# A change to a kernel

A Trainium2 kernel in Tile for eight cores. Each change is traced through the code before it is run; then its result is given, and at the end why.

## The inputs

From the reference program:

~~~python
D_MODEL = 1024
BATCH = 1
SEQ = 1024
DEPTH = 1
CHUNK = 64
N_META = 16
Q_BLOCK = 128
D_MIX = D_MODEL
FOX_HEADS = 8
FOX_HEAD_DIM = 64
FOX_WIDTH = FOX_HEADS * FOX_HEAD_DIM
HG_HEADS = 4
HG_EXPAND = 128
HG_HEAD_V = (D_MIX - FOX_WIDTH) // HG_HEADS
HG_K = HG_HEADS * HG_EXPAND
HG_V = HG_HEADS * HG_HEAD_V
D_FF = -(-8 * D_MODEL // (3 * 256)) * 256
EPS = 1e-6
MASK_VALUE = -1e30
LOG_F_MIN = -30.0
IN_SIZES = (FOX_WIDTH, FOX_WIDTH, FOX_WIDTH, FOX_HEADS, HG_K, HG_K, HG_V, HG_V)
IN_COLS = sum(IN_SIZES)
kernel_name = "hymba_fox_hgrn2_hybrid_trunk"
_drawn_inputs = setup_float32
def setup_float32(seed: int = 0) -> dict:
    key = jax.random.key(0)
    ks = jax.random.split(key, 14)
    nrm = lambda k, shape, s: jax.random.normal(k, shape, jnp.float32) * s
    return {
        "x": nrm(ks[0], (BATCH, SEQ, D_MODEL), 1.0),
        "meta": nrm(ks[1], (N_META, D_MODEL), 1.0),
        "norm_mix_w": 1.0 + nrm(ks[2], (DEPTH, D_MODEL), 0.02),
        "w_in": nrm(ks[3], (DEPTH, D_MODEL, IN_COLS), D_MODEL ** -0.5),
        "fox_f_bias": 2.0 + nrm(ks[4], (DEPTH, FOX_HEADS), 0.5),
        "hgrn_lb_raw": nrm(ks[5], (DEPTH, HG_K), 1.0),
        "hgrn_norm_w": 1.0 + nrm(ks[6], (DEPTH, HG_HEAD_V), 0.02),
        "w_out": nrm(ks[7], (DEPTH, D_MIX, D_MODEL), D_MIX ** -0.5),
        "norm_ffn_w": 1.0 + nrm(ks[8], (DEPTH, D_MODEL), 0.02),
        "w_ffn_gate": nrm(ks[9], (DEPTH, D_MODEL, D_FF), D_MODEL ** -0.5),
        "w_ffn_up": nrm(ks[10], (DEPTH, D_MODEL, D_FF), D_MODEL ** -0.5),
        "w_ffn_down": nrm(ks[11], (DEPTH, D_FF, D_MODEL), D_FF ** -0.5),
        "norm_final_w": 1.0 + nrm(ks[12], (D_MODEL,), 0.02),
    }
def setup_float32(seed=0):
    import zlib
    import numpy as np
    out = dict(_drawn_inputs(seed))
    spreads = {}
    factors = {'meta': 3.198,
     'norm_mix_w': 3.728,
     'hgrn_norm_w': 6.38,
     'norm_ffn_w': 12.284,
     'norm_final_w': 8.34}
    for name, (base, spread) in spreads.items():
        noise = np.random.default_rng([zlib.crc32(name.encode()), seed]).standard_normal(out[name].shape)
        drawn = base * np.exp(spread * noise) if base else spread * noise
        out[name] = __import__('jax').numpy.asarray(drawn.astype(out[name].dtype))
    for name, factor in factors.items():
        out[name] = (out[name] * factor).astype(out[name].dtype)
    return out
def setup_inputs():
    return {k: jnp.asarray(v).astype(jnp.bfloat16) for k, v in setup_float32(0).items()}
~~~

## The kernel

This version passes the check below. Parts that the changes do not touch are left out, as marked.

~~~python
import numpy as np
import ml_dtypes
from contextlib import ExitStack
import concourse.bass as bass
from concourse import mybir
from concourse.kernels.custom_comms import mesh
from concourse.replica_groups import CoreAddress, get_dma_mask_from_physical, logical_to_physical_core_id
F32 = mybir.dt.float32
BF = mybir.dt.bfloat16
U16 = mybir.dt.uint16
ALU = mybir.AluOpType
ACT = mybir.ActivationFunctionType
AX = mybir.AxisListType.X
GROUPS = [list(range(8))]
L = 1024
M = 16
T = L + M
D = 1024
DT = 8
FF = 2816
FT = 22
EPS = 1e-6
def input_shard_spec():
    return {}
# ... lines 25 to 43 left out
def kernel(tc, ins, outs):
    nc = tc.nc
    x, meta, out = ins["x"], ins["meta"], outs[0]
    w_in, w_out = ins["w_in"], ins["w_out"]
    wg, wu, wd = ins["w_ffn_gate"], ins["w_ffn_up"], ins["w_ffn_down"]
    PE, DVE, SC, PO, SP = nc.tensor, nc.vector, nc.scalar, nc.gpsimd, nc.sync
    cb_np, cf_np, cm_np = _consts()
# ... lines 51 to 54 left out
    with es:
# ... lines 56 to 58 left out
        BANKS = {"pr": 2, "s": 2, "sm": 1, "acc": 2, "oh": 1}
        def bank(tag, shape=None, dt=F32):
            return pspool.tile([128, 512] if shape is None else shape, dt, name="b_" + tag, tag=tag, bufs=BANKS[tag])
        cb = const.tile([128, 512], BF, name="cb")
        cf = const.tile([128, 393], F32, name="cf")
        cm = const.tile([128, 512], U16, name="cm")
# ... lines 65 to 70 left out
        xin = [phx.tile([128, D], BF, name=f"xin{i}") for i in range(8)]
        xm = phx.tile([16, D], BF, name="xm")
        nw8 = const.tile([8, 128], BF, name="nw8")
        def load_x(i):
            SP.dma_start(out=xin[i][:], in_=x[0, i * 128:(i + 1) * 128, :])
        load_x(0)
        SP.dma_start(out=cb[:, 0:128], in_=cb_d[:, 0:128])
        SP.dma_start(out=xm[:], in_=meta[:, :])
        load_x(1)
        load_x(2)
        SP.dma_start(out=nw8[:], in_=ins["norm_mix_w"][0, :].rearrange("(t p) -> t p", p=128))
# ... lines 82 to 85 left out
        nwm = const.tile([128, DT], BF, name="nwm")
        fb_b = const.tile([128, 1], BF, name="fb_b")
        hnw_b = const.tile([128, 1], BF, name="hnw_b")
        hnw = const.tile([128, 1], F32, name="hnw")
        nf8 = const.tile([8, 128], BF, name="nf8")
        nfT = const.tile([128, DT], F32, name="nfT")
        nn8 = const.tile([8, 128], BF, name="nn8")
        nnT = const.tile([128, DT], F32, name="nnT")
        c_one = const.tile([128, 1], F32, name="c_one")
        c_eps = const.tile([128, 1], F32, name="c_eps")
        c_mh = const.tile([128, 1], F32, name="c_mh")
# ... lines 97 to 99 left out
        c_40 = const.tile([128, 1], F32, name="c_40")
        DVE.memset(c_40[:], 40.0)
        warm = const.tile([128, 512], BF, name="warm")
# ... lines 103 to 108 left out
        xT = ph1.tile([128, DT, T], BF, name="xT")
        wview = lambda c, n: w_in[0, :, bass.ds(c, n)].rearrange("(t p) c -> p t c", p=128)
        w_vf = ph1.tile([128, DT, 72], BF, name="w_vf")
        w_qk, w_hf, w_hi, w_hq, w_hg = (ph1.tile([128, DT, 128], BF, name=n) for n in ("w_qk", "w_hf", "w_hi", "w_hq", "w_hg"))
        SP.dma_start(out=w_vf[:, :, 0:64], in_=wview(pid * 64 + 1024, 64))
        SP.dma_start(out=w_vf[:, :, 64:72], in_=wview(1536, 8))
        for i in range(4, 8):
            load_x(i)
        SP.dma_start(out=w_hf[:], in_=wview(hh * 128 + 2056, 128))
        SP.dma_start(out=fb_b[:], in_=ins["fox_f_bias"][0:1, bass.ds(pid, 1)].partition_broadcast(128))
        SP.dma_start(out=w_qk[:, :, 0:64], in_=wview(pid * 64, 64))
        SP.dma_start(out=w_qk[:, :, 64:128], in_=wview(pid * 64 + 512, 64))
        SP.dma_start(out=cf[:], in_=cf_d[:, :])
        SP.dma_start(out=cb[:, 128:512], in_=cb_d[:, 128:512])
        SP.dma_start(out=w_hi[:], in_=wview(hh * 128 + 2568, 128))
        SP.dma_start(out=w_hq[:], in_=wview(hh * 128 + 1544, 128))
        SP.dma_start(out=w_hg[:], in_=wview(hh * 128 + 3080, 128))
        SP.dma_start(out=cm[:], in_=cm_d[:, :])
        SP.dma_start(out=hnw_b[:], in_=ins["hgrn_norm_w"][0, :].unsqueeze(1))
        SP.dma_start(out=nf8[:], in_=ins["norm_ffn_w"][0, :].rearrange("(t p) -> t p", p=128))
        SP.dma_start(out=nn8[:], in_=ins["norm_final_w"][:].rearrange("(t p) -> t p", p=128))
        wof = keep.tile([128, 4, D], BF, name="wof", tag="wof")
        woh = keep.tile([128, 4, D], BF, name="woh")
        xown = keep.tile([128, D], BF, name="xown")
        FC = [(i * 512, min(512, FF - i * 512)) for i in range(6)]
        wg_t, wu_t = [], []
        def after(dma, ins):
            tc.add_manual_dep(dma.ins, ins.ins.name, mybir.DependencyInfo(mybir.DependencyClass.Sync, mybir.DependencyReason.DATA), reason="load order")
        def load_gu(pool, i, gates=(None, None)):
            o, n = FC[i]
            for nm, src, lst, gate in (("wg", wg, wg_t, gates[0]), ("wu", wu, wu_t, gates[1])):
                a = pool.tile([128, DT, n], BF, name=f"{nm}{i}", tag=f"{nm}{i}")
                dma = SP.dma_start(out=a[:], in_=src[0, :, o:o + n].rearrange("(t p) c -> p t c", p=128))
                if gate is not None:
                    after(dma, gate)
                lst.append(a)
        SP.dma_start(out=wof[:], in_=w_out[0, 0:512, :].rearrange("(h p) c -> p h c", p=128))
        SP.dma_start(out=woh[:], in_=w_out[0, 512:1024, :].rearrange("(h p) c -> p h c", p=128))
        SP.dma_start(out=xown[:], in_=x[0, bass.ds(pid * 128, 128), :])
        load_gu(keep, 0)
        wg_t.append(keep.tile([128, DT, 512], BF, name="wg1", tag="wg1"))
        wu_t.append(keep.tile([128, DT, 512], BF, name="wu1", tag="wu1"))
        gu_view = lambda w_, i: w_[0, :, i * 512:(i + 1) * 512].rearrange("(t p) c -> p t c", p=128)
        qa = ph2.tile([128, T], BF, name="qa")
        ka = ph2.tile([128, T], BF, name="ka")
        va = ph2.tile([128, 9, 65], BF, name="va")
        c3 = ph2.tile([128, 9, 128], BF, name="c3")
        one_w = ph2.tile([128, 512], F32, name="one_w")
        Ac = ph2.tile([128, 4, 128], BF, name="Ac")
        ho = keep.tile([128, 8, 128], BF, name="ho")
        DVE.memset(ka[64:96, :], 0.0)
        PO.memset(ka[96:128, :], 1.0)
        PO.memset(qa[64:96, :], 1.0)
        DVE.memset(qa[96:128, :], 0.0)
        PO.memset(c3[:], 0.0)
        PO.memset(one_w[:], 1.0)
        PO.memset(va[:, :, 64:65], 1.0)
        PO.memset(Ac[:], 0.0)
        PO.memset(ho[:], 0.0)
        ss = const.tile([128, 9], F32, name="ss")
        rstd = const.tile([128, 9], F32, name="rstd")
        DVE.memset(ss[:], 1.0)
        sq = phx.tile([128, D], BF, name="sq")
        def fold(eng, w_, n):
            return eng.tensor_tensor(out=w_[:, :, 0:n], in0=w_[:, :, 0:n], in1=nwm[:].unsqueeze(2).to_broadcast([128, DT, n]), op=ALU.mult)
        wp = bank("oh")
        def keep_warm(n):
            PE.matmul(wp[:, 0:8], lhsT=warm[:, 0:128], rhs=warm[:, bass.ds(half * 4, 8)], start=True, stop=True)
            for _ in range(n):
                PE.matmul(wp[:], lhsT=warm[:, 0:128], rhs=warm[:], start=True, stop=True)
        E_ = mybir.EngineType
        HN = 528
        own = bass.ds(half * 512, 512)
        own4 = bass.ds(half * 4, 4)
        f32t = lambda name, *sh: ph2.tile([128, *sh], F32, name=name)
        bft = lambda name, *sh: ph2.tile([128, *sh], BF, name=name)
        ch = lambda a, c: a.rearrange("p (n c) -> p n c", c=c)
        rsx = f32t("rsx", T)
        ffz, t9, lfz, lsum = (f32t(n, 9) for n in ("ffz", "t9", "lfz", "lsum"))
# ... lines 188 to 192 left out
        def spread(dst, blocks, n):
            for j, b in enumerate(blocks):
                for r_ in (rh, rlo):
                    PE.matmul(dst[:, j * 128:j * 128 + n], lhsT=r_[:, b:b + 1].to_broadcast([128, 128]), rhs=ident[:, 0:n], start=r_ is rh, stop=r_ is rlo)
        def gram_ss(i):
            pgm = bank("sm")
            for d in range(DT):
                PE.matmul(pgm[:, 0:128], lhsT=xT[:, d, i * 128:(i + 1) * 128], rhs=xT[:, d, i * 128:(i + 1) * 128], start=d == 0, stop=d == DT - 1)
            return pgm
        def gram_diag(i, pgm):
            sqd = phx.tile([128, 128], BF, name="sqd")
            DVE.scalar_tensor_tensor(out=sqd[:], in0=pgm[:, 0:128], scalar=1.0 / D, in1=ident, op0=ALU.mult, op1=ALU.mult, accum_out=ss[:, i:i + 1])
        pvv = [bank("s") for _ in range(2)]
        def vf(b):
            n = 128 if b < 8 else 16
            o = (b % 5) * 80
            for d in range(DT):
                PE.matmul(pvv[b // 5][0:n, o:o + 72], lhsT=xT[:, d, b * 128:b * 128 + n], rhs=w_vf[:, d, :], start=d == 0, stop=d == DT - 1)
        vfs = {4: (0,), 5: (8,), 6: (1,), 7: (2, 3, 4, 5, 6)}
        for k, i in enumerate((0, 8, 1, 2, 3, 4, 5, 6, 7)):
            src = xin[i] if i < 8 else xm
            n = 128 if i < 8 else 16
            tp = bank("acc" if k % 2 else "pr", [128, DT, 128], BF)
            for d in range(DT):
                PE.transpose(tp[:, d, 0:n], src[:, d * 128:(d + 1) * 128], ident[0:n, 0:n])
# ... lines 218 to 224 left out
            if i == 3:
                sq2 = phx.tile([128, D], BF, name="sq2")
# ... lines 227 to 229 left out
            if i == 1:
                pnw = bank("sm", [128, DT], BF)
                PE.transpose(pnw[:], nw8[:], ident[0:8, 0:8])
                DVE.tensor_copy(out=nwm[:], in_=pnw[:])
                fold(PO, w_vf, 72)
                for w_ in (w_qk, w_hi, w_hq, w_hg):
                    fold(PO, w_, 128)
        vf(7)
        SC.activation(out=rstd[:], in_=ss[:], func=ACT.Ln, bias=c_eps[:])
# ... lines 239 to 241 left out
        for nm, l_ in (("wg", wg_t), ("wu", wu_t)):
            l_.append(ph3x.tile([128, DT, 512], BF, name=nm + "2"))
        wg_t.append(ph3x.tile([128, DT, 512], BF, name="wg3"))
        fold(DVE, w_hf, 128)
        rh, rlo = bft("rh", 9), bft("rlo", 9)
        DVE.tensor_copy(out=rh[:], in_=rstd[:])
        DVE.tensor_tensor(out=rlo[:], in0=rstd[:], in1=rh[:], op=ALU.subtract)
        rst4 = f32t("rst4", 4)
        def proj(ps, w_, cols, ds_=range(DT)):
            for d in ds_:
                PE.matmul(ps, lhsT=w_[:, d, :], rhs=xT[:, d, cols], start=d == 0, stop=d == DT - 1)
        px = [bank("acc"), bank("acc"), bank("oh")]
        spread(px[0], range(4), 128)
        spread(px[1], range(4, 8), 128)
# ... lines 256 to 258 left out
        for (g0, g1, n), v in zip(vgrp, pvv):
            o = (g0 + 1) % 9
            DVE.tensor_tensor(out=ffz[0:n, o:o + g1 - g0], in0=v[:, :, bass.ds(64 + pid, 1)].squeeze(2), in1=rstd[0:n, g0:g1], op=ALU.mult)
        DVE.tensor_scalar(out=ffz[:], in0=ffz[:], scalar1=fb_b[:], scalar2=None, op0=ALU.add)
        DVE.scalar_tensor_tensor(out=t9[:], in0=ffz[:], scalar=-1.0, in1=ffz[:], op0=ALU.mult, op1=ALU.min)
        SC.activation(out=t9[:], in_=t9[:], func=ACT.Exp)
# ... lines 265 to 268 left out
        DVE.tensor_copy(out=rst4[:], in_=rstd[:, own4])
        for (g0, g1, n), v in zip(vgrp, pvv):
            DVE.tensor_tensor(out=va[0:n, g0:g1, 0:64], in0=v[:, :, 0:64], in1=rstd[0:n, g0:g1].unsqueeze(2).to_broadcast([n, g1 - g0, 64]), op=ALU.mult)
        for n, cs in ((128, slice(1, 9)), (16, slice(0, 1))):
            DVE.scalar_tensor_tensor(out=lfz[0:n, cs], in0=ffz[0:n, cs], scalar=0.0, in1=t9[0:n, cs], op0=ALU.min, op1=ALU.subtract)
        DVE.tensor_tensor_scan(out=lsum[:], data0=one_w[:, 0:9], data1=lfz[:], initial=0.0, op0=ALU.mult, op1=ALU.add)
        z_f, L_f, bcs = f32t("z_f", HN), f32t("L_f", HN), f32t("bcs", HN)
        pf1, pf2 = bank("pr"), bank("sm")
        proj(pf1[:], w_hf, own)
        proj(pf2[:, 0:16], w_hf, slice(L, T))
        DVE.tensor_tensor(out=z_f[:, 0:512], in0=pf1[:], in1=rsx[:, own], op=ALU.mult)
        DVE.tensor_tensor(out=z_f[:, 512:528], in0=pf2[:, 0:16], in1=rsx[:, L:T], op=ALU.mult)
        DVE.tensor_scalar(out=z_f[:], in0=z_f[:], scalar1=-30.0, scalar2=None, op0=ALU.max)
        SC.activation(out=L_f[:], in_=z_f[:], func=ACT.Exp, scale=-1.0)
        SC.activation(out=L_f[:], in_=L_f[:], func=ACT.Ln, bias=c_one[:])
        def qk_evict(pq, c0, n):
            if c0 < L:
                DVE.scalar_tensor_tensor(out=qa[0:64, c0:c0 + n], in0=pq[0:64, 0:n], scalar=0.125, in1=rsx[0:64, c0:c0 + n], op0=ALU.mult, op1=ALU.mult)
            DVE.tensor_tensor(out=ka[0:64, c0:c0 + n], in0=pq[64:128, 0:n], in1=rsx[64:128, c0:c0 + n], op=ALU.mult)
        def crow(tag, c0, blocks):
            pc = bank(tag)
            for i, b in enumerate(blocks):
                PE.matmul(pc[:, i * 128:(i + 1) * 128], lhsT=c3[:, b, :], rhs=ident, start=True, stop=True)
            n = 512 if c0 < L else 16
            SC.copy(out=ka[64:67, c0:c0 + n], in_=pc[64:67, 0:n])
# ... lines 294 to 296 left out
        pq0 = bank("pr")
        proj(pq0[:], w_qk, slice(0, 512))
        pqm = bank("acc")
        proj(pqm[:, 0:16], w_qk, slice(L, T))
        r1 = f32t("r1", 9)
        ca, cb_, cc_ = (c3[:, :, 64 + i:65 + i].squeeze(2) for i in range(3))
        DVE.tensor_scalar(out=ca, in0=cp[:, 0:9], scalar1=-1.0, scalar2=None, op0=ALU.mult)
        DVE.scalar_tensor_tensor(out=r1[:], in0=cp[:, 0:9], scalar=-1.0, in1=ca, op0=ALU.mult, op1=ALU.subtract)
        DVE.tensor_copy(out=cb_, in_=r1[:])
        DVE.tensor_tensor(out=cc_, in0=r1[:], in1=cb_, op=ALU.subtract)
        crow("sm", 0, (1, 2, 3, 4))
        crow("acc", L, (0,))
        crow("oh", 512, (5, 6, 7, 8))
        SC.preload_act_table_set("exp_and_others")
        pq1 = bank("s")
        proj(pq1[:], w_qk, slice(512, 1024))
        qk_evict(pq0, 0, 512)
        qk_evict(pqm, L, 16)
        DVE.tensor_tensor_scan(out=bcs[:, 512:528], data0=one_w[:, 0:16], data1=L_f[:, 512:528], initial=0.0, op0=ALU.mult, op1=ALU.subtract)
        DVE.tensor_tensor_scan(out=bcs[:, 0:512], data0=one_w[:], data1=L_f[:, 0:512], initial=0.0, op0=ALU.mult, op1=ALU.subtract)
        PO.tensor_tensor(out=z_f[:, 1:512], in0=z_f[:, 1:512], in1=bcs[:, 0:511], op=ALU.add)
        PO.tensor_tensor(out=z_f[:, 513:528], in0=z_f[:, 513:528], in1=bcs[:, 512:527], op=ALU.add)
        de, ds = f32t("de", HN), f32t("ds", 512)
        bv, kv = ch(bcs[:, 0:512], 128), ch(z_f[:, 0:512], 128)
        de_i = PO.tensor_tensor(out=ch(de[:, 0:512], 128), in0=bv[:, :, 127:128].to_broadcast([128, 4, 128]), in1=kv, op=ALU.subtract)
        PO.tensor_tensor(out=de[:, 512:528], in0=bcs[:, 527:528].to_broadcast([128, 16]), in1=z_f[:, 512:528], op=ALU.subtract)
        ms2 = ExitStack()
        ms2.enter_context(tc.issue_after(de_i.ins))
        dds = {}
        for h in (64, 32, 16, 8, 4):
            dd = f32t(f"d{h}", 512)
            bl, kl, dl = (ch(a, 2 * h) for a in (bcs[:, 0:512], z_f[:, 0:512], dd[:]))
            ref = bl[:, :, h - 1:h].to_broadcast([128, 256 // h, h])
            PO.tensor_tensor(out=dl[:, :, 0:h], in0=ref, in1=kl[:, :, 0:h], op=ALU.subtract)
            PO.tensor_tensor(out=dl[:, :, h:], in0=bl[:, :, h:], in1=ref, op=ALU.subtract)
            dds[h] = dd
        dds["q"], dds["k"] = f32t("d4q", 512), f32t("d4k", 512)
        ref = ch(bcs[:, 0:512], 4)[:, :, 1:2].to_broadcast([128, 128, 4])
        PO.tensor_tensor(out=ch(dds["q"][:], 4), in0=ch(bcs[:, 0:512], 4), in1=ref, op=ALU.subtract)
        PO.tensor_tensor(out=ch(dds["k"][:], 4), in0=ref, in1=ch(z_f[:, 0:512], 4), op=ALU.subtract)
        PO.tensor_tensor(out=ch(ds[:, 128:512], 128), in0=bv[:, 1:4, :], in1=bv[:, 0:3, 127:128].to_broadcast([128, 3, 128]), op=ALU.subtract)
        PO.tensor_copy(out=ds[:, 0:128], in_=bcs[:, 0:128])
        ms2.close()
        mx, mxb, nmx = f32t("mx", 8), f32t("mxb", 8), f32t("nmx", 8)
        def p1_tile(j, c):
            nk = min(512, (j + 1) * 128 - c * 512)
            diag = (j + 1) * 128 - c * 512 <= 512
            pS = bank("pr")
            PE.matmul(pS[:, 0:nk], lhsT=qa[:, j * 128:(j + 1) * 128], rhs=ka[:, c * 512:c * 512 + nk], start=True, stop=not diag)
            if diag:
                PE.matmul(pS[:, nk - 128:nk], lhsT=ident, rhs=mk1, start=False, stop=True)
            DVE.tensor_reduce(out=(mx if c == j // 4 else mxb)[:, j:j + 1], in_=pS[:, 0:nk], axis=AX, op=ALU.max)
        def p1_meta(grp):
            pm = bank("sm")
            for i in range(4):
                j = grp * 4 + i
                PE.matmul(pm[:, i * 16:(i + 1) * 16], lhsT=qa[:, j * 128:(j + 1) * 128], rhs=ka[:, L:T], start=True, stop=True)
            g = nmx[:, grp * 4:grp * 4 + 4]
            DVE.tensor_reduce(out=g, in_=ch(pm[:, 0:64], 16), axis=AX, op=ALU.max)
            DVE.tensor_scalar(out=g, in0=g, scalar1=-1.0, scalar2=None, op0=ALU.mult)
        def p1_max(grp):
            g = slice(grp * 4, grp * 4 + 4)
            if grp:
                DVE.scalar_tensor_tensor(out=nmx[:, g], in0=mxb[:, g], scalar=-1.0, in1=nmx[:, g], op0=ALU.mult, op1=ALU.min)
            DVE.scalar_tensor_tensor(out=c3[:, g, 96:97].squeeze(2), in0=mx[:, g], scalar=-1.0, in1=nmx[:, g], op0=ALU.mult, op1=ALU.min)
        def p1_rows(grp):
            pmr = bank("sm")
            for i in range(4):
                PE.matmul(pmr[:, i * 128:(i + 1) * 128], lhsT=c3[:, grp * 4 + i, :], rhs=ident, start=True, stop=True)
            SC.copy(out=qa[96:97, grp * 512:(grp + 1) * 512], in_=pmr[96:97, :])
        fo = keep.tile([128, 8, 64], BF, name="fo")
        pos, pts = {}, {}
        def p2_scores(grp, kb):
            q0 = grp * 512
            pS = bank("s")
            pt = ph2.tile([128, 512], BF, name="pt", tag="pt", bufs=4)
            pts[grp, kb] = pt
            if kb < 0:
                PE.matmul(pS[0:16, :], lhsT=ka[:, L:T], rhs=qa[:, q0:q0 + 512], start=True, stop=True)
                SC.activation(out=pt[0:16, :], in_=pS[0:16, :], func=ACT.Exp)
                return
            lo = max(0, kb * 128 - q0)
            n = 512 - lo
            diag = kb * 128 >= q0
            PE.matmul(pS[:, 0:n], lhsT=ka[:, kb * 128:(kb + 1) * 128], rhs=qa[:, q0 + lo:q0 + 512], start=True, stop=not diag)
            if diag:
                PE.matmul(pS[:, 0:128], lhsT=ident, rhs=mk2, start=False, stop=True)
            SC.activation(out=pt[:, 0:n], in_=pS[:, 0:n], func=ACT.Exp)
        def p2_values(grp, kb):
            pt = pts[grp, kb]
            if kb < 0:
                pos[grp] = bank("acc", [128, 4, 65])
            po = pos[grp]
            n = 16 if kb < 0 else 128
            lo = 0 if kb < 0 else max(0, kb * 128 - grp * 512)
            for j in range(lo // 128, 4):
                PE.matmul(po[:, j, :], lhsT=pt[0:n, j * 128 - lo:(j + 1) * 128 - lo], rhs=va[0:n, kb % 9, :],
                          start=kb < 0 and j == 0, stop=kb == grp * 4 + 3 and j == 3, skip_group_check=True)
        def p2_out(grp):
            po = pos[grp]
            rl = ph2.tile([128, 4], F32, name="rl", tag="rl", bufs=2)
            DVE.reciprocal(out=rl[:], in_=po[:, :, 64:65].squeeze(2))
            return DVE.tensor_tensor(out=fo[:, grp * 4:grp * 4 + 4, :], in0=po[:, :, 0:64], in1=rl[:].unsqueeze(2).to_broadcast([128, 4, 64]), op=ALU.mult)
        vh, vm = bft("vh", 4, 128), ph2.tile([16, 128], BF, name="vm")
        kd = bft("kd", HN)
        bends = bv[:, :, 127:128].squeeze(2)
        dcol, ebe = f32t("dcol", 4), f32t("ebe", 4)
        kdT, kmT = bft("kdT", 4, 128), ph2.tile([16, 128], BF, name="kmT")
        CSC = 0.5 * 128.0 ** -0.5
        zq, thq, zg, thg, q_b, g_b = (bft(n, 512) for n in ("zq", "thq", "zg", "thg", "q_b", "g_b"))
        Xs = {h: bft(f"X{h}", 512) for h in (64, 32, 16, 8, 4, "q", "k")}
        eb, ql, qf = bft("eb", 512), bft("ql", 512), bft("qf", 512)
        lev = lambda h: SC.activation(out=Xs[h][:], in_=dds[h][:], func=ACT.Exp)
        srecv = keep.tile([128, 12, 128], BF, name="srecv")
        sown, s0f, sf, sb = bft("sown", 128), f32t("s0f", 128), f32t("sf", 4, 128), bft("sb", 3, 128)
        bm = lambda i: cm[:, i * 128:(i + 1) * 128].unsqueeze(1).to_broadcast([128, 4, 128])
        def scale_q(h):
            xv, qv = ch(Xs[h][:], 2 * h)[:, :, h:], ch(q_b[:], 2 * h)[:, :, h:]
            DVE.tensor_tensor(out=xv, in0=xv, in1=qv, op=ALU.mult)
        def gram(lk, rq):
            pA = bank("pr", [128, 4, 128])
            for c in range(4):
                PE.matmul(pA[:, c, :], lhsT=lk[:, c * 128:(c + 1) * 128], rhs=rq[:, c * 128:(c + 1) * 128], start=True, stop=True)
            return pA
        def fill(h):
            pA = gram(Xs["k"], Xs["q"]) if h == 2 else gram(Xs[h], Xs[h])
            DVE.copy_predicated(out=Ac[:], mask=bm((16, 8, 4, 2).index(h)), data=pA[:])
        def coarse(pA, h):
            for c in range(4):
                for k in range(64 // h):
                    o = k * 2 * h
                    PE.matmul(pA[o:o + h, c, o + h:o + 2 * h], lhsT=Xs[h][:, c * 128 + o:c * 128 + o + h], rhs=Xs[h][:, c * 128 + o + h:c * 128 + o + 2 * h],
                              start=False, stop=False, skip_group_check=True)
        SC.activation(out=ebe[:], in_=bends, func=ACT.Exp)
        SC.activation(out=kd[:], in_=de[:], func=ACT.Exp)
        p1_meta(0)
        p1_tile(0, 0)
        pvm = bank("acc")
        for d in range(DT):
            PE.matmul(pvm[0:16, 0:128], lhsT=xT[:, d, L:T], rhs=w_hi[:, d, :], start=d == 0, stop=d == DT - 1)
        p1_tile(1, 0)
        qk_evict(pq1, 512, 512)
        SC.activation(out=vm[:], in_=pvm[0:16, 0:128], func=ACT.Copy, scale=rstd[0:16, 8:9])
        ph_v = bank("acc")
        def hi(j):
            for d in range(DT):
                PE.matmul(ph_v[:, j * 128:(j + 1) * 128], lhsT=xT[:, d, bass.ds(half * 512 + j * 128, 128)], rhs=w_hi[:, d, :], start=d == 0, stop=d == DT - 1)
        hi(0)
        p1_tile(2, 0)
        hi(1)
        p1_tile(3, 0)
        p1_max(0)
        hi(2)
        hi(3)
        for j in range(4):
            SC.activation(out=vh[:, j, :], in_=ph_v[:, j * 128:(j + 1) * 128], func=ACT.Copy, scale=rst4[:, j:j + 1])
        lev(64)
        p1_tile(4, 0)
        p1_rows(0)
        phq = bank("acc")
        hq = lambda a, b: proj(phq[:], w_hq, own, range(a, b))
        hq(0, 2)
        tpk = bank("oh", [128, 8, 128], BF)
        PE.transpose(tpk[0:16, 4, :], kd[:, 512:528], ident)
        for b in range(4):
            PE.transpose(tpk[:, b, :], kd[:, b * 128:(b + 1) * 128], ident)
        SC.copy(out=kdT[:], in_=tpk[:, 0:4, :])
        SC.copy(out=kmT[:], in_=tpk[0:16, 4, :])
        p1_tile(5, 0)
        DVE.tensor_tensor(out=dcol[:, 1:4], in0=bends[:, 1:4], in1=bends[:, 0:3], op=ALU.subtract)
        DVE.tensor_copy(out=dcol[:, 0:1], in_=bends[:, 0:1])
        SC.activation(out=dcol[:], in_=dcol[:], func=ACT.Exp)
        hq(2, 5)
        p1_tile(6, 0)
        hq(5, 8)
        DVE.tensor_tensor(out=zq[:], in0=phq[:], in1=rsx[:, own], op=ALU.mult)
        lev(32)
        lev(16)
        SC.activation(out=thq[:], in_=zq[:], func=ACT.Tanh, scale=0.5)
        pst0 = bank("sm", [128, 4, 128])
        PE.matmul(pst0[:, 0, :], lhsT=kmT[:], rhs=vm[:], start=True, stop=True)
        pst = bank("oh", [128, 4, 128])
        for b in range(4):
            PE.matmul(pst[:, b, :], lhsT=kdT[:, b, :], rhs=vh[:, b, :], start=True, stop=True)
        p1_tile(7, 0)
        p2_scores(0, -1)
        DVE.tensor_copy(out=s0f[:], in_=pst0[:, 0, :])
        DVE.tensor_copy(out=sf[:, 0, :], in_=pst[:, 0, :])
        p2_scores(0, 0)
        p1_meta(1)
        p1_tile(4, 1)
        lev(8)
        DVE.scalar_tensor_tensor(out=q_b[:], in0=thq[:], scalar=1.0, in1=zq[:], op0=ALU.add, op1=ALU.mult)
        phg = bank("acc")
        hg = lambda a, b: proj(phg[:], w_hg, own, range(a, b))
        hg(0, 2)
        p1_tile(5, 1)
        for h in (64, 32, 16):
            scale_q(h)
        def sf_step(c):
            return DVE.scalar_tensor_tensor(out=sf[:, c, :], in0=sf[:, c - 1, :], scalar=dcol[:, c:c + 1], in1=pst[:, c, :], op0=ALU.mult, op1=ALU.add)
        sf_step(1)
        p2_values(0, -1)
        p2_scores(0, 1)
        lev(4)
        p1_tile(6, 1)
        sf_step(2)
        p2_values(0, 0)
        hg(2, 4)
        p1_tile(7, 1)
        p2_scores(0, 2)
        lev("q")
        p1_max(1)
        sf3_i = sf_step(3)
        sown_i = DVE.scalar_tensor_tensor(out=sown[:], in0=s0f[:], scalar=ebe[:, 3:4], in1=sf[:, 3, :], op0=ALU.mult, op1=ALU.add)
        PO.tensor_copy(out=srecv[:, 8:12, :], in_=s0f[:].unsqueeze(1).to_broadcast([128, 4, 128]))
        mesh.tile_mesh_allgather_device(tc, srecv[:, 0:8, :], sown[:], "R p f -> S p R f", replica_groups=GROUPS, stream="state")
        SP.dma_start(out=wg_t[1][:], in_=gu_view(wg, 1))
        after(SP.dma_start(out=wu_t[1][:], in_=gu_view(wu, 1)), sf3_i)
        after(SP.dma_start(out=wg_t[2][:], in_=gu_view(wg, 2)), sown_i)
        PO.tensor_copy(out=sb[:], in_=sf[:, 0:3, :])
        pA = bank("pr", [128, 4, 128])
        PE.matmul(pA[:].rearrange("p a b -> p (a b)"), lhsT=warm[:, 0:128], rhs=warm[:], start=True, stop=False, skip_group_check=True)
        for h in (64, 32, 16):
            coarse(pA, h)
        DVE.tensor_copy(out=Ac[:], in_=pA[:])
        p2_values(0, 1)
        p2_scores(0, 3)
        lev("k")
        for h in (8, 4):
            scale_q(h)
        p1_rows(1)
        hg(4, 6)
        fill(8)
        p2_values(0, 2)
        SC.activation(out=eb[:], in_=ds[:], func=ACT.Exp)
        p2_scores(1, -1)
        fill(4)
        DVE.tensor_tensor(out=Xs["q"][:], in0=Xs["q"][:], in1=q_b[:], op=ALU.mult)
        hg(6, 8)
        p2_scores(1, 0)
        DVE.tensor_tensor(out=ql[:], in0=eb[:], in1=q_b[:], op=ALU.mult)
        for c in range(1, 4):
            DVE.tensor_scalar(out=qf[:, c * 128:(c + 1) * 128], in0=ql[:, c * 128:(c + 1) * 128], scalar1=ebe[:, c - 1:c], scalar2=None, op0=ALU.mult)
        fill(2)
        p2_values(0, 3)
        p2_out(0)
        p2_values(1, -1)
        p2_scores(1, 1)
        DVE.tensor_tensor(out=zg[:], in0=phg[:], in1=rsx[:, own], op=ALU.mult)
        DVE.tensor_scalar(out=hnw[:], in0=hnw_b[:], scalar1=0.5 * CSC, scalar2=None, op0=ALU.mult)
        SC.activation(out=thg[:], in_=zg[:], func=ACT.Tanh, scale=0.5)
        p2_values(1, 0)
        poh = bank("oh")
        ssel = srecv[:, bass.ds(hh + 8 - half * 8, 1), :].squeeze(1)
        for c in range(4):
            cs = slice(c * 128, (c + 1) * 128)
            PE.matmul(poh[:, cs], lhsT=vh[:, c, :], rhs=Ac[:, c, :], start=c == 0, stop=False, skip_group_check=True)
        for c in range(1, 4):
            cs = slice(c * 128, (c + 1) * 128)
            PE.matmul(poh[:, cs], lhsT=sb[:, c - 1, :], rhs=ql[:, cs], start=False, stop=False, skip_group_check=True)
        for c in range(4):
            cs = slice(c * 128, (c + 1) * 128)
            PE.matmul(poh[:, cs], lhsT=ssel, rhs=(qf if c else ql)[:, cs], start=False, stop=c == 3, skip_group_check=True)
        o2, og, ms4, rn4 = bft("o2", 512), bft("og", 512), f32t("ms4", 4), bft("rn4", 4)
        SC.activation(out=o2[:], in_=poh[:], func=ACT.Square, scale=CSC * 128 ** -0.5)
        DVE.scalar_tensor_tensor(out=g_b[:], in0=thg[:], scalar=1.0, in1=zg[:], op0=ALU.add, op1=ALU.mult)
        DVE.scalar_tensor_tensor(out=og[:], in0=poh[:], scalar=hnw[:], in1=g_b[:], op0=ALU.mult, op1=ALU.mult)
        p2_scores(1, 2)
        p2_values(1, 1)
        p2_scores(1, 3)
        pn = bank("sm")
        for c in range(4):
            PE.matmul(pn[:, c:c + 1], lhsT=o2[:, c * 128:(c + 1) * 128], rhs=ones_b[:, 0:1], start=True, stop=True)
        DVE.tensor_scalar(out=ms4[:], in0=pn[:, 0:4], scalar1=EPS, scalar2=None, op0=ALU.add)
        PO.tensor_tensor(out=rn4[:], in0=ms4[:], in1=c_mh[:].to_broadcast([128, 4]), op=ALU.pow)
        p2_values(1, 2)
        p2_scores(1, 4)
        p2_values(1, 3)
        p2_scores(1, 5)
        p2_values(1, 4)
        pr4 = bank("sm")
        for c in range(4):
            PE.matmul(pr4[:, c * 128:(c + 1) * 128], lhsT=rn4[:, c:c + 1].to_broadcast([128, 128]), rhs=ident, start=True, stop=True)
        ho_i = DVE.tensor_tensor(out=ho[:, own4, :].rearrange("p a b -> p (a b)"), in0=og[:], in1=pr4[:], op=ALU.mult)
        hr = keep.tile([128, 8, 128], BF, name="hr")
        mesh.tile_mesh_alltoall_device(tc, hr[:], ho[:], replica_groups=GROUPS, stream="hgrn")
        p2_scores(1, 6)
        after(SP.dma_start(out=wu_t[2][:], in_=gu_view(wu, 2)), ho_i)
        p2_values(1, 5)
        p2_scores(1, 7)
        SC.preload_act_table_set("natural_log_exp_and_others")
        tpn = bank("sm", [128, 16], BF)
        PE.transpose(tpn[:, 0:8], nf8[:], ident[0:8, 0:8])
        PE.transpose(tpn[:, 8:16], nn8[:], ident[0:8, 0:8])
        DVE.tensor_copy(out=nfT[:], in_=tpn[:, 0:8])
        DVE.tensor_copy(out=nnT[:], in_=tpn[:, 8:16])
        for kb in (6, 7):
            p2_values(1, kb)
        fo_i = p2_out(1)
        fr = keep.tile([128, 8, 64], BF, name="fr")
        mesh.tile_mesh_alltoall_device(tc, fr[:], fo[:], replica_groups=GROUPS, stream="fox")
        after(SP.dma_start(out=wg_t[3][:, 0:4, :], in_=gu_view(wg, 3)[:, 0:4, :]), fo_i)
        ph = [bank("oh", [128, 4, 128]), bank("acc", [128, 4, 128])]
        fb = lambda c, d: slice((c * 4 + d) * 128, (c * 4 + d + 1) * 128)
        for c in range(2):
            for d in range(4):
                PE.matmul(ph[c][:, d, :], lhsT=xown[:, fb(c, d)], rhs=ident, start=d == 0, stop=False, skip_group_check=True)
        for c in range(2):
            for d in range(4):
                for h in range(4):
                    PE.matmul(ph[c][:, d, :], lhsT=woh[:, h, fb(c, d)], rhs=hr[:, bass.ds(half * 4 + h, 1), :].squeeze(1), start=False, stop=False, skip_group_check=True)
        frp = keep.tile([128, 4, 128], BF, name="frp")
        tpf = bank("sm", [128, 4, 128], BF)
        for j in range(4):
            PE.transpose(tpf[:, j, :], fr[:, 2 * j:2 * j + 2, :].rearrange("p a b -> p (a b)"), ident)
        DVE.tensor_copy(out=frp[:], in_=tpf[:])
        for c in range(2):
            for d in range(4):
                for h in range(4):
                    PE.matmul(ph[c][:, d, :], lhsT=wof[:, h, fb(c, d)], rhs=frp[:, h, :], start=False, stop=d == 3 and h == 3, skip_group_check=True)
        p1.close()
        ph3a = es.enter_context(tc.sbuf_pool(name="ph3a", bufs=1, side="right"))
        p2.close()
        ph3 = es.enter_context(tc.sbuf_pool(name="ph3", bufs=1))
        after(SP.dma_start(out=wg_t[3][:, 4:8, :], in_=gu_view(wg, 3)[:, 4:8, :]), fo_i)
        wu_t.append(ph3a.tile([128, DT, 512], BF, name="wu3"))
        after(SP.dma_start(out=wu_t[3][:], in_=gu_view(wu, 3)), fo_i)
        for i, pool in ((4, ph3), (5, ph3a)):
            load_gu(pool, i, (fo_i, fo_i))
        wd_t = []
        for i in range(6):
            n = min(4, FT - i * 4)
            w_ = ph3.tile([128, n, D], BF, name=f"wd{i}") if i < 4 else keep.tile([128, n, D], BF, name=f"wd{i}", tag=("wg0", "wu0")[i - 4])
            wd_t.append(w_)
        uT, hh_, sqT = (ph3.tile([128, DT, 128], BF, name=n) for n in ("uT", "hh_", "sqT"))
        rsl, rsb = (ph3.tile([128, 128], F32, name=n) for n in ("rsl", "rsb"))
        nfb = lambda d0, n: nfT[:, d0:d0 + n].unsqueeze(2).to_broadcast([128, n, 128])
        gu = ph3.tile([128, FT, 128], BF, name="gu")
        DVE.tensor_tensor(out=uT[:, 0:4, :], in0=ph[0][:], in1=nfb(0, 4), op=ALU.mult)
        SC.activation(out=sqT[:, 0:4, :], in_=ph[0][:], func=ACT.Square, scale=D ** -0.5)
        DVE.tensor_tensor(out=uT[:, 4:6, :], in0=ph[1][:, 0:2, :], in1=nfb(4, 2), op=ALU.mult)
        for d in (6, 7):
            SC.activation(out=uT[:, d, :], in_=ph[1][:, d - 4, :], func=ACT.Copy, scale=nfT[:, d:d + 1])
        SC.activation(out=sqT[:, 4:8, :], in_=ph[1][:], func=ACT.Square, scale=D ** -0.5)
        rsb4 = rsb[:].unsqueeze(1).to_broadcast([128, 4, 128])
        pb = bank("sm")
        for i, (o, n) in enumerate(FC):
            nt = n // 128
            pgu = [(wg_t[i], bank("pr", [128, 4, 128])), (wu_t[i], bank("s", [128, 4, 128]))]
            for half_d in ((range(4), range(4, 8)) if i == 0 else (range(8),)):
                for w_, p_ in pgu:
                    for f in range(nt):
                        for d in half_d:
                            PE.matmul(p_[:, f, :], lhsT=w_[:, d, f * 128:(f + 1) * 128], rhs=uT[:, d, :], start=d == 0 and f == 0, stop=d == DT - 1 and f == nt - 1, skip_group_check=True)
                if i == 0 and half_d[0]:
                    for d in range(DT):
                        PE.matmul(pb[:, 0:128], lhsT=ones_b, rhs=sqT[:, d, :], start=d == 0, stop=d == DT - 1)
                    SC.activation(out=rsl[:], in_=pb[:, 0:128], func=ACT.Ln, bias=c_eps[:])
                    SC.activation(out=rsb[:], in_=rsl[:], func=ACT.Exp, scale=-0.5)
                    SC.preload_act_table_set("silu_and_others")
            pg, pu = pgu[0][1], pgu[1][1]
            gn = ph3.tile([128, 4, 128], F32, name="gn", tag="gn", bufs=2)
            sg = ph3.tile([128, 4, 128], BF, name="sg", tag="sg", bufs=2)
            sr = ph3.tile([128, 4, 128], F32, name="sr", tag="sr", bufs=2)
            DVE.tensor_tensor(out=gn[:, 0:nt, :], in0=pg[:, 0:nt, :], in1=rsb4[:, 0:nt, :], op=ALU.mult)
            SC.activation(out=sg[:, 0:nt, :], in_=gn[:, 0:nt, :], func=ACT.Silu)
            DVE.tensor_tensor(out=sr[:, 0:nt, :], in0=sg[:, 0:nt, :], in1=rsb4[:, 0:nt, :], op=ALU.mult)
            DVE.tensor_tensor(out=gu[:, i * 4:i * 4 + nt, :], in0=pu[:, 0:nt, :], in1=sr[:, 0:nt, :], op=ALU.mult)
            if i == 0:
                for c in range(2):
                    SC.copy(out=hh_[:, c * 4:c * 4 + 4, :], in_=ph[c][:])
        SC.preload_act_table_set("natural_log_exp_and_others")
        for i, w_ in enumerate(wd_t):
            n = min(4, FT - i * 4)
            SP.dma_start(out=w_[:], in_=wd[0, i * 512:i * 512 + n * 128, :].rearrange("(t p) c -> p t c", p=128))
        ya = ph3.tile([128, 7, D], BF, name="ya")
        PO.memset(ya[:], 0.0)
        hnT, sqF = (ph3.tile([128, DT, 128], BF, name=n) for n in ("hnT", "sqF"))
        rs2 = ph3.tile([128, 1], F32, name="rs2")
        yos = [ph3.tile([128, D], BF, name=f"yo{k}") for k in range(2)]
        TA = 72
        PART = (slice(0, TA), slice(TA, 128))
        SPLIT = (((0, 4), (4, 8)), ((0, 4), (4, 7), (7, 8)))
        pds = [[bank(t, [128, 4, PART[k].stop - PART[k].start]) for t in ts] for k, ts in enumerate((("acc", "acc"), ("oh", "sm", "s")))]
        FL = 16
        def acc(k, d):
            b = [d < d1 for d0, d1 in SPLIT[k]].index(True)
            d0, d1 = SPLIT[k][b]
            return pds[k][b][:, d - d0, 0:PART[k].stop - PART[k].start], d == d1 - 1
        def down(k, f, d):
            p_, last = acc(k, d)
            PE.matmul(p_, lhsT=wd_t[f // 4][:, f % 4, d * 128:(d + 1) * 128], rhs=gu[:, f, PART[k]],
                      start=False, stop=f == FT - 1 and last, skip_group_check=True)
        def down_start(k):
            for d in range(DT):
                PE.matmul(acc(k, d)[0], lhsT=ident, rhs=hh_[:, d, PART[k]], start=d in [a for a, _ in SPLIT[k]], stop=False, skip_group_check=True)
        def evict(k, b, act=False):
            d0, d1 = SPLIT[k][b]
            hs = PART[k]
            n = hs.stop - hs.start
            p_ = pds[k][b][:, 0:d1 - d0, 0:n]
            SC.activation(out=sqF[:, d0:d1, hs], in_=p_, func=ACT.Square, scale=D ** -0.5)
            if act:
                SC.activation(out=hnT[:, d0, hs], in_=pds[k][b][:, 0, 0:n], func=ACT.Copy, scale=nnT[:, d0:d1])
            else:
                DVE.tensor_tensor(out=hnT[:, d0:d1, hs], in0=p_, in1=nnT[:, d0:d1].unsqueeze(2).to_broadcast([128, d1 - d0, n]), op=ALU.mult)
        def turn(k, tpo, pst, d0, d1):
            n = PART[k].stop - PART[k].start
            for d in range(d0, d1):
                PE.matmul(pst[0:n, 0:1], lhsT=sqF[:, d, PART[k]], rhs=ones_b[:, 0:1], start=d == 0, stop=d == DT - 1)
            for d in range(d0, d1):
                PE.transpose(tpo[d // 5][0:n, d % 5, :], hnT[:, d, PART[k]], ident)
        def norm(k, tpo, pst):
            n = PART[k].stop - PART[k].start
            SC.activation(out=rs2[0:n, :], in_=pst[0:n, 0:1], func=ACT.Ln, bias=c_eps[0:n, :])
            SC.activation(out=rs2[0:n, :], in_=rs2[0:n, :], func=ACT.Exp, scale=-0.5)
            y2 = yos[k][0:n, :].rearrange("p (a b) -> p a b", b=128)
            DVE.tensor_scalar(out=y2[:, 0:5, :], in0=tpo[0][0:n, :, :], scalar1=rs2[0:n, :], scalar2=None, op0=ALU.mult)
            SC.activation(out=y2[:, 5:8, :], in_=tpo[1][0:n, 0:3, :], func=ACT.Copy, scale=rs2[0:n, :])
# ... lines 717 to 749 left out
        for b, (d0, d1) in enumerate(SPLIT[1]):
            for d in range(d0, d1):
                for f in range(2, FT):
                    down(1, f, d)
                if d == 1:
                    pst = bank("acc")
                    turn(0, tpo, pst, 0, DT)
                    norm(0, tpo, pst)
                    send(0)
                    tpo = [bank("pr", [128, 5, 128], BF) for _ in range(2)]
                    pst = bank("acc")
                if d == 6:
                    turn(1, tpo, pst, 0, 4)
# ... lines 763 to 769 left out
~~~

## The check

Each version is built for the chip and then run in the instruction-level simulator with its race detector on. The run must end, and the outputs must be finite and agree with the reference within bounds. A version can fail by a data race, a semaphore race, a deadlock, NaN or inf, wrong values, a read of memory that it has not written, or a refusal by the build. The simulator fills memory that was never written with NaN and refuses most reads of bytes that still belong to an earlier tile. Tile gives a tile its slot at its first write; tiles of one tag take their slots in the order in which the code first writes them, while other ready work may be reordered; a deadlock over slots is found when the kernel is built. The race detector takes semaphore waits and drains, with what follows from them, as order. Queue order serves between TensorE's matmuls and transposes, except in the row-tile case below; on another engine it does not order a compute instruction's write after an earlier compute instruction's read, whatever the distance. It also counts as data races, when nothing orders them, two engines on one PSUM bank and 32-partition quadrant, reads included; two matmuls from different row tiles of one tiling mode into one bank and quadrant; and two Pool instructions in which different Q7 cores both read or both write the same 16 partitions, the cores being counted from each operand's start partition. A wait on an engine's compute instruction covers its earlier compute instructions. Most reads of SBUF or PSUM bytes last written under another tensor's name are refused, padding included.

## Change 1, to the kernel above

~~~diff
--- before.py
+++ after.py
@@ -410,9 +410,9 @@
         srecv = keep.tile([128, 12, 128], BF, name="srecv")
         sown, s0f, sf, sb = bft("sown", 128), f32t("s0f", 128), f32t("sf", 4, 128), bft("sb", 3, 128)
         bm = lambda i: cm[:, i * 128:(i + 1) * 128].unsqueeze(1).to_broadcast([128, 4, 128])
-        def scale_q(h):
+        def scale_q(h, eng=DVE):
             xv, qv = ch(Xs[h][:], 2 * h)[:, :, h:], ch(q_b[:], 2 * h)[:, :, h:]
-            DVE.tensor_tensor(out=xv, in0=xv, in1=qv, op=ALU.mult)
+            eng.tensor_tensor(out=xv, in0=xv, in1=qv, op=ALU.mult)
         def gram(lk, rq):
             pA = bank("pr", [128, 4, 128])
             for c in range(4):
@@ -450,63 +450,66 @@
         hi(3)
         for j in range(4):
             SC.activation(out=vh[:, j, :], in_=ph_v[:, j * 128:(j + 1) * 128], func=ACT.Copy, scale=rst4[:, j:j + 1])
-        lev(64)
         p1_tile(4, 0)
+        p1_tile(5, 0)
         p1_rows(0)
         phq = bank("acc")
         hq = lambda a, b: proj(phq[:], w_hq, own, range(a, b))
-        hq(0, 2)
+        hq(0, 1)
+        p1_tile(6, 0)
+        hq(1, 2)
         tpk = bank("oh", [128, 8, 128], BF)
         PE.transpose(tpk[0:16, 4, :], kd[:, 512:528], ident)
         for b in range(4):
             PE.transpose(tpk[:, b, :], kd[:, b * 128:(b + 1) * 128], ident)
         SC.copy(out=kdT[:], in_=tpk[:, 0:4, :])
         SC.copy(out=kmT[:], in_=tpk[0:16, 4, :])
-        p1_tile(5, 0)
+        lev(64)
+        p1_tile(7, 0)
         DVE.tensor_tensor(out=dcol[:, 1:4], in0=bends[:, 1:4], in1=bends[:, 0:3], op=ALU.subtract)
         DVE.tensor_copy(out=dcol[:, 0:1], in_=bends[:, 0:1])
         SC.activation(out=dcol[:], in_=dcol[:], func=ACT.Exp)
-        hq(2, 5)
-        p1_tile(6, 0)
-        hq(5, 8)
+        hq(2, 3)
+        p1_meta(1)
+        p1_tile(4, 1)
+        p1_tile(5, 1)
+        p2_scores(0, -1)
+        hq(3, 4)
+        p1_tile(6, 1)
+        p1_tile(7, 1)
+        lev(32)
+        hq(4, 8)
+        lev(16)
+        p1_max(1)
         DVE.tensor_tensor(out=zq[:], in0=phq[:], in1=rsx[:, own], op=ALU.mult)
-        lev(32)
-        lev(16)
         SC.activation(out=thq[:], in_=zq[:], func=ACT.Tanh, scale=0.5)
         pst0 = bank("sm", [128, 4, 128])
         PE.matmul(pst0[:, 0, :], lhsT=kmT[:], rhs=vm[:], start=True, stop=True)
         pst = bank("oh", [128, 4, 128])
         for b in range(4):
             PE.matmul(pst[:, b, :], lhsT=kdT[:, b, :], rhs=vh[:, b, :], start=True, stop=True)
-        p1_tile(7, 0)
-        p2_scores(0, -1)
         DVE.tensor_copy(out=s0f[:], in_=pst0[:, 0, :])
         DVE.tensor_copy(out=sf[:, 0, :], in_=pst[:, 0, :])
         p2_scores(0, 0)
-        p1_meta(1)
-        p1_tile(4, 1)
-        lev(8)
-        DVE.scalar_tensor_tensor(out=q_b[:], in0=thq[:], scalar=1.0, in1=zq[:], op0=ALU.add, op1=ALU.mult)
-        phg = bank("acc")
-        hg = lambda a, b: proj(phg[:], w_hg, own, range(a, b))
-        hg(0, 2)
-        p1_tile(5, 1)
-        for h in (64, 32, 16):
-            scale_q(h)
         def sf_step(c):
             return DVE.scalar_tensor_tensor(out=sf[:, c, :], in0=sf[:, c - 1, :], scalar=dcol[:, c:c + 1], in1=pst[:, c, :], op0=ALU.mult, op1=ALU.add)
         sf_step(1)
+        lev(8)
         p2_values(0, -1)
         p2_scores(0, 1)
+        p1_rows(1)
+        DVE.scalar_tensor_tensor(out=q_b[:], in0=thq[:], scalar=1.0, in1=zq[:], op0=ALU.add, op1=ALU.mult)
+        for h in (64, 32, 16):
+            scale_q(h)
+        for h in (8, 4):
+            scale_q(h, PO)
+        phg = bank("acc")
+        hg = lambda a, b: proj(phg[:], w_hg, own, range(a, b))
+        p2_values(0, 0)
+        p2_scores(0, 2)
         lev(4)
-        p1_tile(6, 1)
+        hg(0, 2)
         sf_step(2)
-        p2_values(0, 0)
-        hg(2, 4)
-        p1_tile(7, 1)
-        p2_scores(0, 2)
-        lev("q")
-        p1_max(1)
         sf3_i = sf_step(3)
         sown_i = DVE.scalar_tensor_tensor(out=sown[:], in0=s0f[:], scalar=ebe[:, 3:4], in1=sf[:, 3, :], op0=ALU.mult, op1=ALU.add)
         PO.tensor_copy(out=srecv[:, 8:12, :], in_=s0f[:].unsqueeze(1).to_broadcast([128, 4, 128]))
@@ -514,39 +517,39 @@
         SP.dma_start(out=wg_t[1][:], in_=gu_view(wg, 1))
         after(SP.dma_start(out=wu_t[1][:], in_=gu_view(wu, 1)), sf3_i)
         after(SP.dma_start(out=wg_t[2][:], in_=gu_view(wg, 2)), sown_i)
-        PO.tensor_copy(out=sb[:], in_=sf[:, 0:3, :])
+        p2_values(0, 1)
+        p2_scores(0, 3)
         pA = bank("pr", [128, 4, 128])
         PE.matmul(pA[:].rearrange("p a b -> p (a b)"), lhsT=warm[:, 0:128], rhs=warm[:], start=True, stop=False, skip_group_check=True)
         for h in (64, 32, 16):
             coarse(pA, h)
+        lev("q")
         DVE.tensor_copy(out=Ac[:], in_=pA[:])
-        p2_values(0, 1)
-        p2_scores(0, 3)
+        PO.tensor_copy(out=sb[:], in_=sf[:, 0:3, :])
+        p2_values(0, 2)
+        p2_values(0, 3)
+        p2_scores(1, -1)
+        p2_out(0)
+        hg(2, 4)
+        fill(8)
         lev("k")
-        for h in (8, 4):
-            scale_q(h)
-        p1_rows(1)
-        hg(4, 6)
-        fill(8)
-        p2_values(0, 2)
+        p2_scores(1, 0)
+        p2_values(1, -1)
         SC.activation(out=eb[:], in_=ds[:], func=ACT.Exp)
-        p2_scores(1, -1)
         fill(4)
         DVE.tensor_tensor(out=Xs["q"][:], in0=Xs["q"][:], in1=q_b[:], op=ALU.mult)
-        hg(6, 8)
-        p2_scores(1, 0)
+        hg(4, 8)
         DVE.tensor_tensor(out=ql[:], in0=eb[:], in1=q_b[:], op=ALU.mult)
+        fill(2)
         for c in range(1, 4):
             DVE.tensor_scalar(out=qf[:, c * 128:(c + 1) * 128], in0=ql[:, c * 128:(c + 1) * 128], scalar1=ebe[:, c - 1:c], scalar2=None, op0=ALU.mult)
-        fill(2)
-        p2_values(0, 3)
-        p2_out(0)
-        p2_values(1, -1)
         p2_scores(1, 1)
+        p2_values(1, 0)
         DVE.tensor_tensor(out=zg[:], in0=phg[:], in1=rsx[:, own], op=ALU.mult)
         DVE.tensor_scalar(out=hnw[:], in0=hnw_b[:], scalar1=0.5 * CSC, scalar2=None, op0=ALU.mult)
         SC.activation(out=thg[:], in_=zg[:], func=ACT.Tanh, scale=0.5)
-        p2_values(1, 0)
+        p2_scores(1, 2)
+        p2_values(1, 1)
         poh = bank("oh")
         ssel = srecv[:, bass.ds(hh + 8 - half * 8, 1), :].squeeze(1)
         for c in range(4):
@@ -562,8 +565,6 @@
         SC.activation(out=o2[:], in_=poh[:], func=ACT.Square, scale=CSC * 128 ** -0.5)
         DVE.scalar_tensor_tensor(out=g_b[:], in0=thg[:], scalar=1.0, in1=zg[:], op0=ALU.add, op1=ALU.mult)
         DVE.scalar_tensor_tensor(out=og[:], in0=poh[:], scalar=hnw[:], in1=g_b[:], op0=ALU.mult, op1=ALU.mult)
-        p2_scores(1, 2)
-        p2_values(1, 1)
         p2_scores(1, 3)
         pn = bank("sm")
         for c in range(4):
@@ -582,7 +583,6 @@
         hr = keep.tile([128, 8, 128], BF, name="hr")
         mesh.tile_mesh_alltoall_device(tc, hr[:], ho[:], replica_groups=GROUPS, stream="hgrn")
         p2_scores(1, 6)
-        after(SP.dma_start(out=wu_t[2][:], in_=gu_view(wu, 2)), ho_i)
         p2_values(1, 5)
         p2_scores(1, 7)
         SC.preload_act_table_set("natural_log_exp_and_others")
@@ -596,6 +596,7 @@
         fo_i = p2_out(1)
         fr = keep.tile([128, 8, 64], BF, name="fr")
         mesh.tile_mesh_alltoall_device(tc, fr[:], fo[:], replica_groups=GROUPS, stream="fox")
+        after(SP.dma_start(out=wu_t[2][:], in_=gu_view(wu, 2)), fo_i)
         after(SP.dma_start(out=wg_t[3][:, 0:4, :], in_=gu_view(wg, 3)[:, 0:4, :]), fo_i)
         ph = [bank("oh", [128, 4, 128]), bank("acc", [128, 4, 128])]
         fb = lambda c, d: slice((c * 4 + d) * 128, (c * 4 + d + 1) * 128)
~~~

### Trace

1. The diff, hunk by hunk.
   - `scale_q(h, eng=DVE)`: gains an engine argument. It touches `Xs[h]` (SBUF, bf16, 128 x 512) and `q_b`.
   - Large hunk, first part: `lev(64)` moves down. `p1_tile(5..7, 0)`, `p1_meta(1)`, `p1_tile(4..7, 1)`, `p1_max(1)` and `p2_scores(0, -1)` move up. `hq` is cut into 0-1, 1-2, 2-3, 3-4, 4-8. Tags are `pr`, `sm`, `acc`, `s`.
   - Large hunk, second part: `p1_rows(1)` moves up. `q_b` and the scales of 64, 32, 16 move down. The scales of 8 and 4 move up and onto `PO`. `phg` is created after `pos[0]`. `lev(4)` stays as an unchanged line.
   - Next: `sb` copy, `lev("q")`, `lev("k")`, `fill`, `p2_*` and `hg` pieces are reordered. Tags are `pr`, `s`, `acc`.
   - `p2_scores(1, 2)` and `p2_values(1, 1)` move ahead of `poh`.
   - The `wu_t[2]` load moves after `p2_out(1)` and is gated by `fo_i`.

2. First pass maxima. Does `p1_max(1)` still read complete data? It reads `mxb[:, 4:8]`, `mx[:, 4:8]` and `nmx[:, 4:8]`. `p1_tile(4, 0)` has `c == j // 4` as 0 == 1, so it writes `mxb` column 4; tiles (5..7, 0) write columns 5..7. Tiles (4..7, 1) write `mx` 4..7, and `p1_meta(1)` writes `nmx` 4..7. All eight tiles and the meta call stand above `p1_max(1)` in the new order. The operands are complete.

3. Row 96 of `qa`. The first pass needs `qa[96:97, 512:1024]` at 0, while `p1_rows(1)` writes the negated maximum there. `p1_rows(1)` now follows `p2_scores(0, 1)`, which is after `p1_tile(7, 1)`, the last first-pass reader of those columns. The first reader that wants the maximum is `p2_scores(1, -1)`, further down. Likewise `p1_rows(0)` precedes `p2_scores(0, -1)`. Columns 512:1024 of rows 0:64 come from `qk_evict(pq1, 512, 512)`, above `p1_tile(4, 0)`. This stands.

4. Accumulations in pieces. `proj` has `start=d == 0, stop=d == DT - 1`. The pieces of `hq` cover d = 0, 1, 2, 3, 4..7: one start, one stop, all eight d. For `hg` they are 0-1, 2-3, 4-7, again complete. Do the matmuls in between disturb the open group? They write tiles of tags `pr`, `sm`, `s`, `oh`, or another `acc` tile, and two live tiles never share a bank, so a start elsewhere clears no bits of `phq`. Both groups finish before their readers `zq` and `zg`.

5. Tag `acc`, two slots. First-write order is now `pvm`, `ph_v`, `phq`, `pos[0]`, `phg`, `pos[1]`. `phq` takes the slot of `pvm`, whose reader `vm` is earlier. `pos[0]` takes that of `ph_v`, released after the four `vh` activations. `phg` at `hg(0, 2)` needs `phq`, released by `zq`, which stands earlier and waits only for `hq(4, 8)`. `pos[1]` at `p2_values(1, -1)` needs `pos[0]`, whose last reader `p2_out(0)` stands above it and needs only `p2_values(0, 3)`. No cycle is found.

6. Tags `sm`, `oh`, `pt`. `sm` with one slot runs `p1_meta(0)`, `p1_rows(0)`, `p1_meta(1)`, `pst0`, `p1_rows(1)`, `pn`; each has its readers before the next in code. `oh` runs `tpk`, `pst`, `poh`; `sf_step(3)` reads `pst` last, before `poh`. `pt` has four slots: the outstanding score tiles number at most two or three, for instance (1,-1) and (1,0) before `p2_values(1, -1)`. That fits.

7. `scale_q` on Pool: legality. `eng.tensor_tensor(out=xv, in0=xv, in1=qv, op=ALU.mult)` has all operands in SBUF, bf16, starting at partition 0. No PSUM operand occurs, which the Trainium skill's PSUM page forbids for GpSimd. Each Q7 core serves its own 16 partitions, all operands starting alike, so within this instruction no two cores meet on one group. The engine is legal for this work.

8. `scale_q`: who writes `Xs[h]` first? The writer is `lev = lambda h: SC.activation(out=Xs[h][:], in_=dds[h][:], func=ACT.Exp)`. Take each trip in the new order.
   - h = 64: `lev(64)` follows the `kmT` copy, far above. Written.
   - h = 32 and 16: `lev(32)` and `lev(16)` stand around `hq(4, 8)`, above. Written.
   - h = 8: `lev(8)` stands after `sf_step(1)`, above the loop. Written.
   - h = 4: the loop `for h in (8, 4): scale_q(h, PO)` is followed by `phg = bank("acc")`, `hg = ...`, `p2_values(0, 0)`, `p2_scores(0, 2)` and only then `lev(4)`.
   So the question is whether any earlier line writes `Xs[4]`. It is made by `bft(f"X{h}", 512)` and no memset or other write of it is printed; `dds[4]` is a different tile, `d4`.

9. Following h = 4. `xv = ch(Xs[4][:], 8)[:, :, 4:]`, so 64 groups of 4 columns, 256 of 512, are read on every partition. Tile derives dependencies from the order in which accesses are written: the Pool multiply is the first access, and `lev(4)` becomes a later write that must wait behind it. No reordering can turn this round. The multiply therefore reads 256 columns under the name `X4` that nothing has written: either NaN fill or bytes of an earlier tile. This happens on every core and every schedule.

10. What would follow if that read were let through? `lev(4)` then overwrites all 512 columns with plain exponentials, without `q_b`. `fill(4)` would use the unscaled `Xs[4]` in `gram(Xs[h], Xs[h])`, giving finite but wrong entries in `Ac`. The NaN would be erased before reaching an output. The read itself is met first.

11. Remaining places. `lev("q")` precedes its product with `q_b`, and `lev("k")` precedes `fill(2)`. `sb` is copied on Pool before `poh` reads it, with `sf_step(2)` before. `pA` is evicted into `Ac` before `fill(8)`. `wu_t[2]` is loaded well before its block i = 2 of the FFN, and `fo_i` is defined at its new place.

12. Weighing. The order of maxima, banks and accumulation groups holds up. The one fault is the Pool scaling of `Xs[4]` issued before `lev(4)`. It is certain on every schedule, and as a read of unwritten bytes it precedes the wrong values it would leave. The forecast is that the version fails by reading memory that was never written or still belongs to another tile.

Verdict before the run: it reads memory that it has not written, or goes out of bounds (chance of passing: 3 in 100).

### Result

The version read memory that it had not written, or went out of bounds.

~~~text
concourse.bass_interp.WorkerFailure: Worker process crashed during simulation: 1 (exit code 1), 2 (exit code 1), 3 (exit code 1), 4 (exit code 1), 5 (exit code 1), 6 (exit code 1), 7 (exit code 1), 8 (exit code 1)
Worker 1 raised RuntimeError: Attempt to read data for sbuf tensor X4_607 (id: 103) accessed memory that's uninitialized
(The other workers' errors are in this exception's `raised`, and on stderr.)
~~~

## Trying a fix

Steps 8 and 9 found this fault. The message's X4_607 (id: 103) is the SBUF tile `Xs[4]`: the trip h = 4 of `scale_q(h, PO)` reads it before `lev(4)`, its producer. Placing that trip after `lev(4)` supplies the data and keeps the work on Pool.

~~~diff
--- before.py
+++ after.py
@@ -502,6 +502,5 @@
         for h in (64, 32, 16):
             scale_q(h)
-        for h in (8, 4):
-            scale_q(h, PO)
+        scale_q(8, PO)
         phg = bank("acc")
         hg = lambda a, b: proj(phg[:], w_hg, own, range(a, b))
@@ -509,4 +508,5 @@
         p2_scores(0, 2)
         lev(4)
+        scale_q(4, PO)
         hg(0, 2)
         sf_step(2)
~~~

Each `Xs[h]` is now written by its `lev(h)` before its scaling, and `scale_q(4, PO)` still precedes `fill(4)`. The move adds no tile and no instruction. The Pool multiply waits for `lev(4)` and `q_b`, neither of which needs a later Pool result, so no cycle arises. The remaining risk is a second fault hidden in the large reordering, but the slot orders of `acc`, `sm`, `oh` and `pt` recount cleanly. Chance of passing: 90 in 100.

The patched version passed the check.

The run confirms the cure on the simulator; the patched version was not run on a chip. `scale_q(8, PO)` keeps its place, and both multiplies stay on Pool. Given up is only the early place of the h = 4 multiply, now written after `p2_scores(0, 2)` and `lev(4)`. Moving `lev(4)` above the loop should serve too, but was not tried. The change's other reorderings were run only together.

## Why change 1 failed

The rule is that Tile builds dependencies from the order in which the code writes the accesses, so a producer written below its reader waits for that reader and cannot supply it. It comes from the code's order and the refusal of unwritten bytes. In the kernel before the change, `lev(4)` stood well above its scaling loop, which came after `lev("k")`.

A chip would be harmed too (not run): the missing factor `q_b` would leave wrong numbers in `Ac`.

The trace in hindsight. The forecast was right. Steps 8 and 9 decided it, and both hold. The patched version's pass shows that no further fault of the kind that the check finds stood behind this one.

The `acc` and `sm` orders of steps 5 and 6 are borne out by the patched version, which leaves them as they were.

To carry over. When a reordering moves a loop over several tiles ahead of other code, check for every trip, the last included, that the line producing that trip's tile still stands above it.
